# A change to a kernel

A Trainium2 kernel in Tile. Each change is traced through the code before it is run; then its result is given, and at the end why.

## The inputs

From the reference program:

~~~python
D_MODEL = 2048
BATCH = 1
SEQ = 256
DEPTH = 1
MLA_HEADS = 8
MLA_Q_RANK = 512
MLA_KV_RANK = 256
MLA_NOPE_DIM = 128
MLA_ROPE_DIM = 64
MLA_QK_DIM = MLA_NOPE_DIM + MLA_ROPE_DIM
MLA_V_DIM = 128
MLA_WIDTH = MLA_HEADS * MLA_V_DIM
ROPE_THETA = 10000.0
Q_BLOCK = 128
NEG_INF = -1e30
GLA_HEADS = 4
GLA_VALUE_DIM = D_MODEL // 2
GLA_KEY_DIM = GLA_VALUE_DIM // 2
GLA_HEAD_K = GLA_KEY_DIM // GLA_HEADS
GLA_HEAD_V = GLA_VALUE_DIM // GLA_HEADS
GLA_GATE_RANK = 16
GLA_GATE_TAU = 16.0
GLA_CHUNK = 64
MIX_WIDTH = MLA_WIDTH + GLA_VALUE_DIM
IN_SPLITS = (MLA_Q_RANK, MLA_KV_RANK, MLA_ROPE_DIM,
             GLA_KEY_DIM, GLA_KEY_DIM, GLA_VALUE_DIM, GLA_GATE_RANK, GLA_VALUE_DIM)
IN_COLS = sum(IN_SPLITS)
D_FF = -(-8 * D_MODEL // (3 * 256)) * 256
N_MOD = 6
RMS_EPS = 1e-6
N_META = 16
HEAD_DIM = 128
FOX_HEADS = 6
FOX_W = FOX_HEADS * HEAD_DIM
DIFF_HEADS = 4
DIFF_QK = 64
DIFF_V = 128
DIFF_W = DIFF_HEADS * DIFF_V
CONV_CH = 768
CONV_WIDTH = 31
D_FF_2 = 5632
O_FQ = 0
def setup_inputs(seed=0):
    out = dict(first_inputs(seed))
    for name, value in second_inputs(seed + 1).items():
        if name != "x":
            out[name + "_2"] = value
    return out
def setup_inputs(seed=0):
    import zlib
    import numpy as np
    out = dict(_drawn_inputs(seed))
    spreads = {}
    factors = {'g_pre_mix': 2.675,
     'g_post_mix': 3.994,
     'g_q': 8.0,
     'g_kv': 5.933,
     'g_gla': 13.775,
     'g_pre_ffn': 4.081,
     'g_post_ffn': 16.978,
     'b_f_2': 48.255,
     'lam_q1_2': 200.0,
     'lam_k1_2': 4.9,
     'lam_q2_2': 33.472,
     'lam_k2_2': 20.035,
     'g_sub_2': 53.874,
     'b_dw_2': 22.354,
     'ln_b_2': 119.866,
     'ln_g_2': 44.708,
     'g_pre_mix_2': 3.128,
     'g_post_mix_2': 12.417,
     'g_pre_ffn_2': 3.314,
     'g_post_ffn_2': 14.428}
    for name, (base, spread) in spreads.items():
        noise = np.random.default_rng([zlib.crc32(name.encode()), seed]).standard_normal(out[name].shape)
        drawn = base * np.exp(spread * noise) if base else spread * noise
        out[name] = __import__('jax').numpy.asarray(drawn.astype(out[name].dtype))
    for name, factor in factors.items():
        out[name] = (out[name] * factor).astype(out[name].dtype)
    return out
~~~

## The kernel

This version passes the check below. Parts that the changes do not touch are left out, as marked.

~~~python
import math
from collections import deque
from contextlib import ExitStack, contextmanager
import numpy as np
import concourse.bacc as bacc
import concourse.bass as bass
import concourse.tile as tile
from concourse import mybir
from concourse.bass_utils import run_bass_kernel_spmd
F32 = mybir.dt.float32
F32R = mybir.dt.float32r
BF16 = mybir.dt.bfloat16
I32 = mybir.dt.int32
# ... lines 14 to 18 left out
T = 256
D = 2048
KT = 16
NM = 16
# ... lines 23 to 28 stand in the diff
            3.958120942115784e-09, 1.0231815394945443e-11, 2.1538326678737072e-14)
TWO_PI_12 = (6.28125, 0.0019350051879882812, 3.019813448190689e-07)
MAGIC = 12582912.0
INV_FREQ = np.array([
# ... lines 33 to 39 left out
for _name, _w in (
    ("b_ada", 96), ("g_pre_mix", 16), ("g_post_mix", 16), ("g_pre_ffn", 16), ("g_post_ffn", 16),
# ... lines 42 to 48 stand in the diff
NCOLS = _n
KC = {n: i * 128 for i, n in enumerate(("ident", "tri", "swap", "dup", "swapdup", "mask"))}
# ... lines 51 to 55 left out
def pipe(items, stages, every=1):
# ... lines 57 to 63 left out
class Sides:
    def __init__(self):
        self.q = deque()
    def add(self, gen):
        self.q.append(gen)
    def pump(self, n=1):
        while n and self.q:
            try:
                next(self.q[0])
                n -= 1
            except StopIteration:
                self.q.popleft()
    def drain(self):
# ... lines 77 to 83 stand in the diff
        self.ctx = ctx
        self.cp = pool("const", 1)
        self.bp = pool("big", 1)
        self.wp = pool("wsplit", self.PIECES)
# ... lines 88 to 92 left out
        self.items, self.next_dma, self.next_item = [], 0, 0
        self.used, self.raws, self.cur = {}, {}, None
# ... lines 95 to 100 stand in the diff
        return f"{s}_{self.n}"
    @contextmanager
    def phase(self, h2=0, h1=0, f=False, raw=0, own=None):
# ... lines 104 to 118 left out
        for k, v in old.items():
            setattr(self, k, v)
        if raw:
            del self.raw_pools[own or "rawx"]
# ... lines 123 to 130 stand in the diff
    def h1(self, shape, dt=F32, s="h1"):
        return self.p1.tile(shape, dt, tag="h1", name=self.nm(s))
    def sm(self, shape, dt=F32, s="sm"):
        return self.sp.tile(shape, dt, tag="sm", name=self.nm(s))
    def const(self, shape, dt=F32, s="c", pool=None):
        return (pool or self.cp).tile(shape, dt, name=self.nm(s), tag=self.nm(s))
    def own(self, shape, dt=F32, s="own"):
        return self.const(shape, dt, s, self.pc)
    def ps(self, s="ps"):
        return self.pp.tile([128, 512], F32, tag="ps", name=self.nm(s))
    def col(self, name, i=0, n=1):
        o, w = COLS[name]
        return self.cols[:, o + i:o + i + n]
# ... lines 144 to 152 stand in the diff
                return
            pool, bufs = self.raw_pools[key]
            if self.used.get(key, 0) >= bufs:
                return
            self.used[key] = self.used.get(key, 0) + 1
            self.next_dma += 1
            n = ap.shape[1]
            raw = pool.tile([128, 2048], F32, tag="raw", name=self.nm("raw"))
            self.nc.sync.dma_start(raw[:, :n], ap)
            self.raws[j] = raw
    def split_next(self):
        nc = self.nc
        while self.cur is None:
# ... lines 166 to 171 stand in the diff
            if kind == "ada":
# ... lines 173 to 178 stand in the diff
        n = left.pop(0)
        hi = self.wp.tile([128, 1024], F32R, tag="whi", name=self.nm("whi"))
        lo = self.wp.tile([128, 1024], F32R, tag="wlo", name=self.nm("wlo"))
# ... lines 182 to 184 left out
        if not left:
            self.cur = None
# ... lines 187 to 200 stand in the diff
            f()
    def gemv(self, raw, v, j):
        c = v * 16 + j
        self.nc.vector.scalar_tensor_tensor(out=raw, in0=raw, scalar=1.0, in1=self.csilu, op0=ALU.mult,
# ... lines 205 to 211 stand in the diff
            if v == 5:
                self.nc.vector.tensor_tensor(out=self.mod2, in0=self.ada[:, 80:96],
                                             in1=self.col("g_post_ffn", 0, 16), op=ALU.mult)
    def ada_bias(self, c, n):
        a = self.ada[:, c:c + n]
        self.nc.vector.tensor_tensor(out=a, in0=a, in1=self.col("b_ada", c, n), op=ALU.add)
    def mm3(self, ps, whi, wlo, xhi, xlo, start, stop, share=False):
        mm = self.nc.tensor.matmul
        mm(ps, whi, xhi, start=start, stop=False, skip_group_check=share)
        mm(ps, whi, xlo, start=False, stop=False, skip_group_check=share)
        mm(ps, wlo, xhi, start=False, stop=stop, skip_group_check=share)
    def split_hi_lo(self, dst, src, W, eng=None):
        self.nc.scalar.copy(dst[:, 0, :W], src)
        self.nc.vector.tensor_tensor(out=dst[:, 1, :W], in0=src, in1=dst[:, 0, :W].bitcast(F32), op=ALU.subtract)
    def rstd_from(self, ps, W, n, eps, out=None):
        nc = self.nc
        r = self.h1([128, W], s="rstd") if out is None else out
        nc.scalar.activation(r, ps, AF.Sqrt, scale=1.0 / n, bias=self.eps[eps])
        nc.vector.reciprocal(r, r)
# ... lines 231 to 253 stand in the diff
        self.add_w(I["w_in2_last"], (1024, 1024))
# ... lines 255 to 262 stand in the diff
        for i, it in enumerate(self.items[lo:hi]):
            out.append(it)
            want = (i + 1) * len(adas) // n
            out += adas[done:want]
            done = want
        self.items[lo:hi] = out
    def setup(self):
# ... lines 270 to 288 stand in the diff
            nc.vector.memset(t, e)
# ... lines 290 to 396 stand in the diff
        nc.vector.scalar_tensor_tensor(out=t, in0=xk, scalar=gcol, in1=rstd, op0=ALU.mult, op1=ALU.mult)
        h = (self.h2 if heap else self.hh)([128, 2, L], F32R, s="h")
        if shift is None:
            self.split_hi_lo(h, t, W)
        else:
            nc.scalar.activation(h[:, 0, :W], t, AF.Identity, bias=shift)
            nc.vector.scalar_tensor_tensor(out=h[:, 1, :W], in0=t, scalar=shift, in1=h[:, 0, :W].bitcast(F32),
                                           op0=ALU.add, op1=ALU.subtract)
        return h
# ... lines 406 to 414 left out
    def ntile2(self, outs, hs, W, offs, pump=None, lead=None):
# ... lines 416 to 420 left out
        for k in range(0, KT, 8 // m):
            hi, lo, _ = self.take()
            for i in range(8 // m):
                for t, (ps, w, off) in enumerate(zip(outs, W, offs)):
                    c = slice((i * m + t) * 128, (i * m + t) * 128 + 128)
                    h = hs[k + i]
                    self.mm3(ps[:, :w], hi[:, c], lo[:, c], h[:, 0, off:off + w], h[:, 1, off:off + w],
                             start=(k + i == 0), stop=(k + i == KT - 1))
            if pump:
# ... lines 430 to 474 stand in the diff
        res = []
        for lo, hi, nfeat in ((0, 4, 512), (4, 6, 256)):
            st = self.ps("cst")
            for i in range(lo, hi):
                sq = self.h1([128, W], s="sq")
# ... lines 480 to 483 left out
        for lo, hi, nfeat, st in res:
# ... lines 485 to 490 left out
    def m_uk(self, sides):
        nc = self.nc
        for n in range(8):
            if n % 4 == 0:
                hi, lo, _ = self.take()
            if n % 2 == 0:
                ps = self.ps("kn")
            p = ps[:, (n % 2) * 256:(n % 2) * 256 + 256]
            for k in range(2):
                c = slice(((n % 4) * 2 + k) * 128, ((n % 4) * 2 + k) * 128 + 128)
# ... lines 501 to 507 stand in the diff
        pss = [[self.ps("vm"), self.ps("vm")], [self.ps("vm"), self.ps("vm")]]
        for k in range(2):
            hi, lo, _ = self.take()
# ... lines 511 to 525 left out
    def m_uq(self, sides, j):
        nc = self.nc
        for n in range(3):
            ps = self.ps("uq")
            for k in range(4):
                i = n * 4 + k
                if i % 6 == 0:
                    hi, lo, _ = self.take()
                c = slice((i % 6) * 128, (i % 6) * 128 + 128)
# ... lines 535 to 541 stand in the diff
                t = self.h1([128, T], s="q")
                nc.scalar.copy(t, ps[:, :T])
                t1 = self.h1([128, T], s="qc")
                nc.vector.tensor_tensor(out=t1, in0=t, in1=self.cos, op=ALU.mult)
                def fin(t=t, t1=t1):
                    p = self.ps("sw")
                    nc.tensor.matmul(p[:, :T], self.swap, t, start=True, stop=True)
                    nc.vector.tensor_tensor(out=t, in0=p[:, :T], in1=self.sin, op=ALU.mult)
                    nc.vector.tensor_tensor(out=t1, in0=t1, in1=t, op=ALU.add)
                    self.qr[j] = t1
                self.deferred.append(fin)
            sides.pump(1)
            if n == 0:
# ... lines 555 to 562 stand in the diff
        self.krot = self.h1([128, T], s="krot")
        t = self.h1([128, T], s="krs")
        nc.vector.tensor_tensor(out=self.krot, in0=p[:, 0:T], in1=self.cos, op=ALU.mult)
# ... lines 566 to 588 left out
    def gla(self):
# ... lines 590 to 618 left out
        def st2(h):
# ... lines 620 to 626 left out
            at = self.attn_bufs[h % 2]
# ... lines 628 to 630 left out
            nc.scalar.copy(kd[:, 0:128], ps[:, 256:384])
            nc.scalar.copy(kd[0:64, 128:256], ps[0:64, 384:512])
# ... lines 633 to 639 stand in the diff
            outs = [pa[:, 0:256], pb[:, 0:256], pa[:, 256:512]]
            for n in range(3):
                p = slice((n % 2) * 64, (n % 2) * 64 + 64)
                nc.tensor.matmul(outs[n], d["kd"][p, (n // 2) * 128:(n // 2) * 128 + 128], vslice(n, h),
                                 start=True, stop=True)
            st = [self.h1([128, 256], s="state") for _ in range(3)]
# ... lines 646 to 650 left out
        def st4(h):
            d = S.pop(h)
            ps = self.ps("go")
            mm = nc.tensor.matmul
# ... lines 655 to 661 stand in the diff
                       skip_group_check=True)
            ss = self.sm([128, 2], s="gss")
            og = self.h2([128, 512], s="og")
# ... lines 665 to 674 left out
    def gla_out(self):
        nc = self.nc
        S = {}
        def s0(h):
            og = self.gla_o[h]
# ... lines 680 to 686 stand in the diff
            for v in range(2):
# ... lines 688 to 695 left out
    def mla(self):
        nc = self.nc
        sc = 192 ** -0.5
        mm = nc.tensor.matmul
        S = {}
# ... lines 701 to 707 stand in the diff
            mm(ps[:, 128:384], qn[:, 128:256], kn, start=True, stop=False)
            mm(ps[:, 128:384], qr[r, 128:256], kr[r, :], start=False, stop=False)
            mm(ps[:, 256:384], self.identb, self.maskb, start=False, stop=True)
# ... lines 711 to 756 left out
    def out_proj_a(self, sides, src, W):
        order = ORDER1 if W == T else ORDER2
        self.pss = [self.ps("o") for _ in range(4)]
        self.half(src, order[:8], W, True, sides)
        for s in sides:
            s.drain()
    def half(self, src, ks, W, first, sides=()):
# ... lines 764 to 776 left out
    def out_proj_b(self, src, W, gain):
        order = ORDER1 if W == T else ORDER2
        self.f = self.fp.tile([128, KT, HQ], F32, name=self.nm("f"), tag="f")
        self.gain = gain
        self.half(src, order[8:], W, False)
        hs = [src[i] for i in order]
        for n in range(4, KT):
            ps = self.ps("o")
            self.ntile(ps[:, :W], hs, W)
            self.evac_f(ps, n, W, True, True)
# ... lines 787 to 805 left out
        st = self.ps("st")
# ... lines 807 to 814 left out
    def residual(self, W, off, stats, gain, shift=None):
        nc = self.nc
        Wx, o = stats
        rstd = self.post_norm(W)
        self.h = [None] * KT
        st = self.ps("st2")
# ... lines 821 to 845 left out
    def final(self):
        rstd = self.post_norm(T)
        for k in range(0, KT, 2):
            self.add_residual(k, T, NM, rstd)
            self.nc.sync.dma_start(self.out[:, k:k + 2, :], self.x[:, k:k + 2, NM:L])
    def ffn_items(self, pre):
        I = self.I
# ... lines 853 to 859 left out
    def ffn_core(self, conv, gain, lead):
# ... lines 861 to 865 left out
        for pi, (j0, nj) in enumerate(PARTS):
            hid = []
            pend = []
            def finish():
                for v in pend:
                    t = self.hid()
                    self.split_hi_lo(t, v, T)
                    hid.append(t)
                pend.clear()
            def evac(j, pg, pu):
# ... lines 876 to 914 left out
            for n in range(KT):
                ps = self.ps("d")
# ... lines 917 to 922 stand in the diff
            self.nc.sync.dma_start(self.dbg[name], ap)
    def in_proj2_first(self, lead):
        self.first = [self.ps("p2") for _ in range(4)]
# ... lines 926 to 931 left out
        def pump():
            tick[0] += 1
            if tick[0] % 2:
                self.sa.pump(1)
            self.sb.pump(1)
# ... lines 937 to 953 left out
        ps = self.ps("p2")
# ... lines 955 to 976 left out
        kind, i = what
# ... lines 978 to 997 left out
        elif kind in ("fq", "dq"):
# ... lines 999 to 1002 left out
        elif kind in ("fk", "dk"):
# ... lines 1004 to 1067 left out
        st = self.ps("mu")
# ... lines 1069 to 1073 left out
        st = self.ps("var")
# ... lines 1075 to 1081 left out
        rstd = self.rstd_from(st[:, :HQ], HQ, 768, 1e-6)
# ... lines 1083 to 1097 left out
        mm = nc.tensor.matmul
        q, k, v = self.u["fq", h], self.u["fk", h], self.u["fv", h]
        e = self.ident[0:6, h:h + 1]
        ps = self.ps("fs")
# ... lines 1102 to 1138 left out
        mm = nc.tensor.matmul
        ps = self.ps("fo")
# ... lines 1141 to 1164 left out
        mm = nc.tensor.matmul
# ... lines 1166 to 1187 left out
        mm = nc.tensor.matmul
# ... lines 1189 to 1309 left out
    def run(self):
# ... lines 1311 to 1313 left out
        mod, gf, mod2 = [self.const([128, 16], s="mod") for _ in range(3)]
# ... lines 1315 to 1321 stand in the diff
                with self.phase(h1=12):
                    v.tensor_tensor(out=mod, in0=self.ada[:, 32:48], in1=self.col("g_post_mix", 0, 16), op=ALU.mult)
                    self.out_proj_b(self.o, T, at(mod))
                    self.o = None
                with self.phase(h2=16, h1=12):
# ... lines 1327 to 1329 left out
                    self.split_hi_lo(shift, self.ada[:, 48:64], 16)
                    self.ffn_core(False, at(mod2), self.residual(T, NM, (T, NM), at(gf), shift))
                with self.phase(h1=12):
# ... lines 1333 to 1350 stand in the diff
    return t if k_order is None else t[:, :, k_order]
def cols_of(v):
    return v.reshape(-1, 128).T
# ... lines 1354 to 1374 left out
def layouts(i):
    f = np.float32
    a = {}
    a["x"] = i["x"][0].T.reshape(16, 128, 256).transpose(1, 0, 2)
    a["meta"] = i["meta_tokens_2"].T.reshape(16, 128, 16).transpose(1, 0, 2)
# ... lines 1380 to 1389 stand in the diff
    uqs = []
    for j in range(4):
        rope = np.concatenate([uq[:, 2 * j, 128:], uq[:, 2 * j + 1, 128:]], 1)
# ... lines 1393 to 1398 left out
    base = dict(fq=0, fk=768, fv=1536, dq=2310, dk=2822, dv=3334, ca=3846, cg=4614)
# ... lines 1400 to 1413 left out
    def put(name, v):
        o, n = COLS[name]
        cols[:, o:o + n] = v.reshape(128, n)
    for n in ("b_ada", "g_pre_mix", "g_post_mix", "g_pre_ffn", "g_post_ffn", "g_q", "g_kv", "g_pre_mix_2",
              "g_post_mix_2", "g_pre_ffn_2", "g_post_ffn_2", "g_sub_2", "b_dw_2", "ln_g_2", "ln_b_2"):
# ... lines 1419 to 1424 stand in the diff
    p = np.arange(128)
    kc = np.zeros((128, 6, 128), f)
    kc[p, 0, p] = 1
# ... lines 1428 to 1439 left out
    I = {}
    for name, v in arrays.items():
        I[name] = nc.dram_tensor(f"in_{name}", list(v.shape), mybir.dt.from_np(v.dtype), kind="ExternalInput").ap()
# ... lines 1443 to 1456 left out
~~~

## The check

Each version is built for the chip and then run in the instruction-level simulator with its race detector on. The run must end, and the outputs must be finite and agree with the reference within bounds. A version can fail by a data race, a semaphore race, a deadlock, NaN or inf, wrong values, a read of memory that it has not written, or a refusal by the build. The simulator fills memory that was never written with NaN and refuses most reads of bytes that still belong to an earlier tile. Tile gives a tile its slot at its first write; tiles of one tag take their slots in the order in which the code first writes them, while other ready work may be reordered; a deadlock over slots is found when the kernel is built.

## Change 1, to the kernel above

~~~diff
--- before.py
+++ after.py
@@ -23,6 +23,8 @@
 L = T + NM
 HQ = L - 14
 FF = 44
+PE_ADA = (4, 3)
+CHUNKS = ((0, 2), (2, 6), (6, 10), (10, 16))
 PARTS = ((0, 15), (15, 15), (30, 14))
 NEG = -1.0e30
 TWO_PI_7 = (6.25, 0.03271484375, 0.000469207763671875, 1.2516975402832031e-06,
@@ -42,7 +44,7 @@
     ("g_q", 4), ("g_kv", 2),
     ("g_pre_mix_2", 16), ("g_post_mix_2", 16), ("g_pre_ffn_2", 16), ("g_post_ffn_2", 16),
     ("g_sub_2", 1), ("w_dw_2", 186), ("b_dw_2", 6), ("ln_g_2", 6), ("ln_b_2", 6), ("w_ffn_conv_2", 132),
-    ("inv_freq", 1), ("rope_sign", 1),
+    ("inv_freq", 1), ("c", 16), ("rope_sign", 1),
 ):
     COLS[_name] = (_n, _w)
     _n += _w
@@ -77,7 +79,7 @@
         while self.q:
             self.pump(1)
 class Kernel:
-    RAW, PIECES = 4, 3
+    RAW, PIECES = 4, 4
     def __init__(self, nc, tc, ctx, I, out, dbg=None):
         self.nc, self.tc, self.I, self.out, self.dbg = nc, tc, I, out, dbg
         pool = lambda name, bufs, **kw: ctx.enter_context(tc.tile_pool(name=name, bufs=bufs, **kw))
@@ -95,6 +97,9 @@
         self.ready = deque()
         self.deferred = []
         self.yp = None
+        self.dma_limit = 1 << 30
+        self.n_ready = 0
+        self.pending_ada, self.take_no, self.ada_due = None, 0, 0
         self.rx = self.const([128, L], s="rx")
     def nm(self, s):
         self.n += 1
@@ -123,8 +128,6 @@
     def h2(self, shape, dt=F32, s="h2"):
         return self.p2.tile(shape, dt, tag="h2", name=self.nm(s))
     def hid(self):
-        if self.yp:
-            return self.ytile()
         return self.h2([128, 2, T], F32R, s="hid")
     def hh(self, shape, dt=F32R, s="hh"):
         return self.hp.tile(shape, dt, tag="hh", name=self.nm(s))
@@ -144,9 +147,11 @@
     def add_w(self, ap, pieces, pool="raw"):
         self.items.append(("w", ap, pieces, pool))
     def ada_item(self, v, j, pool="raw"):
+        if v in PE_ADA:
+            return ("rows", self.I["w_ada_rows"][PE_ADA.index(v), j], (v, j), pool)
         return ("ada", self.I["w_ada"][v, j], (v, j), pool)
     def issue_dma(self):
-        while self.next_dma < len(self.items):
+        while self.next_dma < min(len(self.items), self.dma_limit):
             j = self.next_dma
             _, ap, _, key = self.items[j]
             if key not in self.raw_pools:
@@ -166,6 +171,8 @@
             if self.next_item == len(self.items):
                 return False
             j = self.next_item
+            if j not in self.raws:
+                return False
             self.next_item += 1
             kind, ap, info, key = self.items[j]
             raw = self.raws.pop(j)
@@ -173,6 +180,8 @@
                 self.gemv(raw, *info)
                 self.used[key] -= 1
                 self.issue_dma()
+            elif kind == "rows":
+                self.ready.append((raw, info, key))
             else:
                 self.cur = [raw, list(info), 0, key]
         raw, left, o, key = self.cur
@@ -187,14 +196,59 @@
             self.used[key] -= 1
             self.issue_dma()
         self.ready.append((hi, lo, n))
+        self.n_ready += 1
         return True
     def fill(self):
-        while len(self.ready) < self.PIECES - 1 and self.split_next():
+        while self.n_ready < self.PIECES - 1 and self.split_next():
             pass
     def take(self):
+        self.rows()
+        while not self.n_ready:
+            self.split_next()
+            self.rows()
         p = self.ready.popleft()
+        self.n_ready -= 1
         self.fill()
+        self.take_no += 1
+        if self.pending_ada and self.take_no >= self.ada_due:
+            self.finish_ada()
         return p
+    def rows(self):
+        mm = self.nc.tensor.matmul
+        while self.ready and isinstance(self.ready[0][1], tuple):
+            raw, (v, j), key = self.ready.popleft()
+            last = j == (15 if v > 0 else 3)
+            if j == 0:
+                self.pa = self.ps("pa")
+            for g in range(4):
+                mm(self.pa[32 * g:32 * g + 32, :], self.c32[:, j if v > 0 else 4 * j + g, :],
+                   raw[:, 512 * g:512 * g + 512], start=(j == 0), stop=last, skip_group_check=True)
+            self.used[key] -= 1
+            self.issue_dma()
+            if last:
+                self.nc.scalar.copy(self.arows, self.pa)
+                def fin(v=v):
+                    ps = self.ps("pa2")
+                    n, c = (4, v * 16) if v > 0 else (1, -4 * v)
+                    for i in range(4):
+                        mm(ps[:, i:4 * n:4], self.arows[:, i * 128:i * 128 + 128],
+                           self.ident[:, 0:128:32] if v > 0 else self.ones[:, 0:1],
+                           start=(i == 0), stop=True, skip_group_check=True)
+                    self.nc.vector.tensor_tensor(out=self.ada[:, c:c + 4 * n], in0=ps[:, 0:4 * n],
+                                                 in1=self.col("b_ada", c, 4 * n), op=ALU.add)
+                self.pending_ada = fin
+                self.ada_due = self.take_no + 2
+    def finish_ada(self):
+        if self.pending_ada:
+            self.pending_ada()
+            self.pending_ada = None
+    def gemv_first(self):
+        while self.items[self.next_item][0] == "ada":
+            _, _, info, key = self.items[self.next_item]
+            self.gemv(self.raws.pop(self.next_item), *info)
+            self.next_item += 1
+            self.used[key] -= 1
+            self.issue_dma()
     def flush(self):
         d, self.deferred = self.deferred, []
         for f in d:
@@ -205,7 +259,7 @@
                                             op1=ALU.mult, accum_out=self.ada[:, c:c + 1])
         if self.startup:
             self.ada_bias(c, 1)
-            if v == 0:
+            if v == 0 or j >= 8:
                 self.group_ready(j)
         elif j == 15:
             self.ada_bias(v * 16, 16)
@@ -231,23 +285,48 @@
         return r
     def plan(self):
         I = self.I
-        for k in range(16):
-            self.items += [self.ada_item(1, k, "start"), self.ada_item(0, k, "start")]
-            self.add_w(I["w_in_t"][k], (1024, 896), "start")
+        self.prog = []
+        rest, base = [], 0
+        for c, (k0, k1) in enumerate(CHUNKS):
+            slots = 2 * (k1 - k0)
+            done = 0
+            def share(i):
+                nonlocal done
+                while done < len(rest) * (i + 1) // slots:
+                    done += 1
+                    self.put_g2(rest[done - 1])
+            for k in range(k0, k1):
+                self.items.append(self.ada_item(1, k, "start"))
+                share(2 * (k - k0))
+                if k < 8:
+                    self.items.append(self.ada_item(0, k, "start"))
+                if 3 <= k < 11:
+                    q, i = divmod(k + 5, 4)
+                    self.items.append(("rows", I["w_shift"][q - 2, i], (-q, i), "start"))
+                share(2 * (k - k0) + 1)
+                self.add_w(I["w_g1"][k], (896,))
+                self.prog.append(("g1", k))
+            n = 3 * (k1 - k0) // 2
+            rest = [(c, i, base + i) for i in range(n)]
+            base += n
+        self.n_main = len(self.prog)
         lo = len(self.items)
-        for i in range(4):
-            for q in range(4):
-                self.add_w(I["w_vr"][i, q], (1024, 1024))
+        for it in rest:
+            self.put_g2(it)
         self.add_w(I["w_uk"], (1024, 1024))
         self.add_w(I["w_uv"], (1024, 1024))
         for j in range(4):
             self.add_w(I["w_uq"][j], (768, 768))
         for n in range(16):
             self.add_w(I["w_out"][n], (1024, 1024))
-        self.mix_ada(lo, len(self.items) - 1, (2, 4, 3))
+        both = [self.ada_item(v, j) for j in range(16) for v in (2, 4)]
+        both += [self.ada_item(3, j) for j in range(16)]
+        late = len(self.items) - 14
+        self.spread(late, len(self.items) - 1, both[36:])
+        self.spread(lo, late, both[:36])
         n = len(self.items)
         self.ffn_items("")
-        self.mix_ada(n + 2, n + 28, (5,))
+        self.spread(n + 2, n + 28, [self.ada_item(5, j) for j in range(16)])
         for i in range(21):
             for c in range(2):
                 self.add_w(I["w_in2"][i, c], (1024, 1024))
@@ -255,8 +334,11 @@
         for n in range(KT):
             self.add_w(I["w_out2"][n], (1024, 1024))
         self.ffn_items("2")
-    def mix_ada(self, lo, hi, vs):
-        adas = [self.ada_item(v, j) for v in vs for j in range(16)]
+    def put_g2(self, it):
+        c, i, j = it
+        self.add_w(self.I["w_g2"][j], (1024, 1024))
+        self.prog += [("g2", c, 2 * i), ("g2", c, 2 * i + 1)]
+    def spread(self, lo, hi, adas):
         n = hi - lo
         out = []
         done = 0
@@ -270,19 +352,11 @@
         nc, I = self.nc, self.I
         nc.sync.dma_start(self.csilu, I["c"].partition_broadcast(128))
         self.x = self.bp.tile([128, KT, L], F32, name="xres", tag="xres")
-        for g in range(4):
-            nc.sync.dma_start(self.x[:, 4 * g:4 * g + 4, NM:L], I["x"][:, 4 * g:4 * g + 4, :])
         self.cols = self.const([128, NCOLS], s="cols")
         nc.scalar.dma_start(self.cols, I["cols"])
-        kc = self.const([128, 6 * 128], s="kc")
-        nc.scalar.dma_start(kc, I["kc"])
-        k = lambda n: kc[:, KC[n]:KC[n] + 128]
-        self.ident, self.tri, self.swap, self.dup, self.swapdup = (
-            k("ident"), k("tri"), k("swap"), k("dup"), k("swapdup"))
+        nc.vector.memset(self.c32, 0.0)
         self.ones = self.const([128, 128], s="ones")
         nc.vector.memset(self.ones, 1.0)
-        self.identb = self.const([128, 128], BF16, s="identb")
-        self.maskb = self.const([128, 128], BF16, s="maskb")
         self.eps = {}
         for e in (1e-6, 1e-5):
             t = self.const([128, 1], s="eps")
@@ -290,107 +364,189 @@
             self.eps[e] = t
         self.halfpi = self.const([128, 1], s="halfpi")
         nc.vector.memset(self.halfpi, math.pi / 2)
+        self.ada = self.const([128, 96], s="ada")
+        nc.scalar.activation(self.csilu, self.csilu, AF.Silu)
+        nc.scalar.activation(self.c32[:, :, 0], self.col("c", 0, 16), AF.Silu)
+    def load_x(self):
+        for g in range(4):
+            self.nc.sync.dma_start(self.x[:, 4 * g:4 * g + 4, NM:L], self.I["x"][:, 4 * g:4 * g + 4, :])
+    def load_consts(self):
+        nc, I = self.nc, self.I
+        nc.scalar.dma_start(self.pos_i, I["positions"].partition_broadcast(128))
+        kc = self.const([128, 6 * 128], s="kc")
+        nc.scalar.dma_start(kc, I["kc"])
+        k = lambda n: kc[:, KC[n]:KC[n] + 128]
+        self.ident, self.tri, self.swap, self.dup, self.swapdup = (
+            k("ident"), k("tri"), k("swap"), k("dup"), k("swapdup"))
         self.bf = self.const([128, 1], s="bf")
         nc.scalar.dma_start(self.bf[0:6, :], I["b_f_2"])
         nc.scalar.dma_start(self.x[:, :, 0:NM], I["meta"])
-        nc.scalar.activation(self.csilu, self.csilu, AF.Silu)
-        nc.vector.tensor_copy(self.identb, self.ident)
-        nc.vector.tensor_copy(self.maskb, k("mask"))
-        self.ada = self.const([128, 96], s="ada")
+        nc.scalar.dma_start(self.wgu[64:81, :], I["wgu"])
+        nc.scalar.dma_start(self.ggla, I["g_gla"].partition_broadcast(128))
+        self.identb = self.const([128, 128], BF16, s="identb")
+        self.maskb = self.const([128, 128], BF16, s="maskb")
+        self.mask = k("mask")
     def rope_tables(self):
         nc = self.nc
         v = nc.vector
-        nc.scalar.dma_start(self.wgu[64:81, :], self.I["wgu"])
-        nc.scalar.dma_start(self.ggla, self.I["g_gla"].partition_broadcast(128))
-        self.pos_i = self.h1([128, T], I32, s="posi")
-        nc.scalar.dma_start(self.pos_i, self.I["positions"].partition_broadcast(128))
+        self.cos, self.sin = self.cs[:, 0], self.cs[:, 1]
+        v.tensor_copy(self.identb, self.ident)
+        v.tensor_copy(self.maskb, self.mask)
+        yield
         r = self.h1([128, T], s="ang")
         k1 = self.h1([128, T], s="k1")
         k0 = self.h1([128, T], s="k0")
         v.tensor_copy(r, self.pos_i)
+        yield
         v.tensor_scalar(out=r, in0=r, scalar1=self.col("inv_freq"), scalar2=None, op0=ALU.mult)
         yield
         v.tensor_scalar(out=k0, in0=r, scalar1=1.0 / (2 * math.pi), scalar2=None, op0=ALU.mult)
+        yield
         v.tensor_scalar(out=k1, in0=k0, scalar1=1.0 / 4096, scalar2=MAGIC, op0=ALU.mult, op1=ALU.add)
+        yield
         v.tensor_scalar(out=k1, in0=k1, scalar1=MAGIC, scalar2=None, op0=ALU.subtract)
+        yield
         v.scalar_tensor_tensor(out=k0, in0=k1, scalar=-4096.0, in1=k0, op0=ALU.mult, op1=ALU.add)
+        yield
         v.tensor_scalar(out=k0, in0=k0, scalar1=MAGIC, scalar2=MAGIC, op0=ALU.add, op1=ALU.subtract)
         yield
         for c in TWO_PI_7:
             v.scalar_tensor_tensor(out=r, in0=k1, scalar=-4096.0 * c, in1=r, op0=ALU.mult, op1=ALU.add)
+            yield
             v.scalar_tensor_tensor(out=r, in0=k0, scalar=-c, in1=r, op0=ALU.mult, op1=ALU.add)
             yield
         v.tensor_scalar(out=k0, in0=r, scalar1=1.0 / (2 * math.pi), scalar2=MAGIC, op0=ALU.mult, op1=ALU.add)
+        yield
         v.tensor_scalar(out=k0, in0=k0, scalar1=MAGIC, scalar2=None, op0=ALU.subtract)
+        yield
         for c in TWO_PI_12:
             v.scalar_tensor_tensor(out=r, in0=k0, scalar=-c, in1=r, op0=ALU.mult, op1=ALU.add)
+            yield
         v.tensor_scalar(out=r, in0=r, scalar1=3.1415925, scalar2=-3.1415925, op0=ALU.min, op1=ALU.max)
         yield
-        self.cos = self.own([128, T], s="cos")
-        self.sin = self.own([128, T], s="sin")
         nc.scalar.activation(k1, r, AF.Abs)
+        yield
         nc.scalar.activation(self.sin, r, AF.Sin)
+        yield
         nc.scalar.activation(self.cos, k1, AF.Sin, bias=self.halfpi, scale=-1.0)
+        yield
         v.tensor_scalar(out=self.sin, in0=self.sin, scalar1=self.col("rope_sign"), scalar2=None, op0=ALU.mult)
         yield
     def block1(self):
         nc = self.nc
         x, W = self.x, T
-        self.startup = True
-        with self.phase(h1=12, raw=7, own="start"):
-            st = self.ps("st")
-            for k in range(KT):
-                sq = self.h1([128, W], s="sq")
-                nc.scalar.activation(sq, x[:, k, NM:L], AF.Square)
-                nc.tensor.matmul(st[:, :W], self.ones, sq, start=(k == 0), stop=(k == KT - 1))
-            rstd = self.rstd_from(st[:, :W], W, D, 1e-6)
-            self.h = [None] * KT
-            gs = self.own([128, 16], s="gs")
-            def group_ready(k):
-                nc.vector.scalar_tensor_tensor(out=gs[:, k:k + 1], in0=self.ada[:, 16 + k:17 + k], scalar=1.0,
-                                               in1=self.col("g_pre_mix", k), op0=ALU.add, op1=ALU.mult)
-                self.h[k] = self.make_h(x[:, k, NM:L], rstd, gs[:, k:k + 1], W, self.ada[:, k:k + 1])
-            self.group_ready = group_ready
-            self.fill()
-            banks = [self.ps("qk") for _ in range(8)]
-            for k in range(KT):
-                for p in range(2):
-                    hi, lo, n = self.take()
-                    for i in range(n // 128):
-                        t = 8 * p + i
-                        c = slice(i * 128, i * 128 + 128)
-                        self.mm3(banks[t // 2][:, (t % 2) * 256:(t % 2) * 256 + 256], hi[:, c], lo[:, c],
-                                 self.h[k][:, 0, :W], self.h[k][:, 1, :W],
-                                 start=(k == 0 and t % 2 == 0), stop=(k == KT - 1), share=True)
-            self.startup = False
         sides = Sides()
-        with self.phase(h2=20, h1=13, own="mix1"):
-            self.tmp = self.own([128, KT, T], s="scratch")
-            self.qg = [self.tmp[:, i] for i in range(4)]
-            self.kg = [self.tmp[:, 4 + i] for i in range(4)]
-            self.kn = [self.tmp[:, 8 + i] for i in range(8)]
+        with self.phase(own="mix1"):
+            self.kq = self.own([128, 8, T], s="kq")
+            self.qg = [self.kq[:, i] for i in range(4)]
+            self.kg = [self.kq[:, 4 + i] for i in range(4)]
+            self.vr = [self.own([128, 512], s="vr") for _ in range(8)]
             self.wgu = self.own([128, 512], s="wgu")
             self.ggla = self.own([128, 256], s="ggla")
-            self.o = [None] * 16
-            self.vg, self.gr = {}, {}
-            self.qn, self.qr = {}, {}
-            sides.add(self.mla_pre(banks))
-            for i in range(4):
-                nc.scalar.copy(self.tmp[:, 2 * i:2 * i + 2].rearrange("p a b -> p (a b)"), banks[3 + i])
-            self.kra = self.h1([128, T], s="kra")
-            nc.vector.memset(self.kra[64:128, :], 1.0)
-            nc.scalar.copy(self.kra[0:80, :], banks[7][0:80, :T])
-            sides.add(self.rope_tables())
-            sides.add(self.gate())
-            for what in "vr":
-                for g in range(2):
-                    self.vr(sides, g, what)
-            self.m_uk(sides)
-            self.m_uv(sides)
-            sides.add(self.mla())
-            for j in range(4):
-                self.m_uq(sides, j)
-            self.out_proj_a([sides], self.o, T)
+            self.cs = self.own([128, 2, T], s="cs")
+            with self.phase(h1=12, raw=3, own="start"):
+                self.load_x()
+                self.pos_i = self.h1([128, T], I32, s="posi")
+                self.load_consts()
+                self.dma_limit = 1 << 30
+                self.issue_dma()
+                rope = self.rope_tables()
+                self.startup = True
+                self.early = []
+                self.group_ready = self.early.append
+                self.gemv_first()
+                st = self.ps("st")
+                for k in range(KT):
+                    sq = self.h1([128, W], s="sq")
+                    nc.scalar.activation(sq, x[:, k, NM:L], AF.Square)
+                    nc.tensor.matmul(st[:, :W], self.ones, sq, start=(k == 0), stop=(k == KT - 1))
+                rstd = self.rstd_from(st[:, :W], W, D, 1e-6)
+                self.h = [None] * KT
+                gs = self.own([128, 16], s="gs")
+                def group_ready(k):
+                    nc.vector.scalar_tensor_tensor(out=gs[:, k:k + 1], in0=self.ada[:, 16 + k:17 + k], scalar=1.0,
+                                                   in1=self.col("g_pre_mix", k), op0=ALU.add, op1=ALU.mult)
+                    self.h[k] = self.make_h(x[:, k, NM:L], rstd, gs[:, k:k + 1], W, self.ada[:, k:k + 1])
+                for k in self.early:
+                    group_ready(k)
+                self.group_ready = group_ready
+                self.fill()
+                self.g1 = [self.ps("g1") for _ in range(4)]
+                for it in self.prog[:self.n_main]:
+                    self.step(it)
+                    next(rope, None)
+                for _ in rope:
+                    pass
+                self.startup = False
+            with self.phase(h2=13, h1=13, own="mix1b"):
+                self.kn = {}
+                self.o = [None] * 16
+                self.qn, self.qr = {}, {}
+                sides.add(self.mla_pre())
+                self.kra = self.h1([128, T], s="kra")
+                nc.vector.memset(self.kra[64:128, :], 1.0)
+                nc.scalar.copy(self.kra[0:80, :], self.g1[3][0:80, :T])
+                sides.add(self.gate())
+                for it in self.prog[self.n_main:]:
+                    self.step(it)
+                    sides.pump(1)
+                self.h = None
+                sides.add(self.gla())
+                sides.add(self.gla_out())
+                self.m_uk(sides)
+                self.m_uv(sides)
+                sides.add(self.mla())
+                for j in range(4):
+                    self.m_uq(sides, j)
+                self.out_proj_a([sides], self.o, T)
+    def step(self, it):
+        hi, lo, n = self.take()
+        if it[0] == "g1":
+            k = it[1]
+            h = self.h[k]
+            for t in range(7):
+                c = slice(t * 128, t * 128 + 128)
+                self.mm3(self.g1[t // 2][:, (t % 2) * 256:(t % 2) * 256 + 256], hi[:, c], lo[:, c],
+                         h[:, 0, :T], h[:, 1, :T], start=(k == 0 and t % 2 == 0), stop=(k == KT - 1), share=True)
+            return
+        _, c, p = it
+        k0, k1 = CHUNKS[c]
+        g, q = divmod(p, (k1 - k0) // 2)
+        if q == 0:
+            self.g2 = [self.ps("g2") for _ in range(2)]
+        for b in range(2):
+            ps = self.g2[b]
+            for j in range(2):
+                k = k0 + 2 * q + j
+                h = self.h[k]
+                first, last = k == k0, k == k1 - 1
+                if g < 2:
+                    for t in range(2):
+                        w = slice(j * 512 + (2 * b + t) * 128, j * 512 + (2 * b + t) * 128 + 128)
+                        self.mm3(ps[:, t * 256:t * 256 + 256], hi[:, w], lo[:, w], h[:, 0, :T], h[:, 1, :T],
+                                 start=(first and t == 0), stop=last, share=True)
+                else:
+                    mm = self.nc.tensor.matmul
+                    w = slice(j * 512, j * 512 + 512)
+                    t = slice(b * 128, b * 128 + 128)
+                    mm(ps, h[:, 0, t], hi[:, w], start=first, stop=False)
+                    mm(ps, h[:, 0, t], lo[:, w], start=False, stop=False)
+                    mm(ps, h[:, 1, t], hi[:, w], start=False, stop=last)
+            if last:
+                self.gather(c, g, b, ps)
+    def gather(self, c, g, b, ps):
+        nc = self.nc
+        t = self.vr[2 * g - 4 + b] if g >= 2 else self.kq[:, 4 * g + 2 * b:4 * g + 2 * b + 2].rearrange(
+            "p a b -> p (a b)")
+        if c == 0:
+            nc.scalar.copy(t, ps)
+        else:
+            nc.vector.tensor_tensor(out=t, in0=ps, in1=t, op=ALU.add)
+        if c == len(CHUNKS) - 1 and g >= 4:
+            nc.scalar.activation(t, t, AF.Silu)
+            g2 = self.ggla.unsqueeze(1).to_broadcast([128, 2, 256])
+            t3 = t.rearrange("p (a b) -> p a b", a=2)
+            nc.vector.tensor_tensor(out=t3, in0=t3, in1=g2, op=ALU.mult)
     def make_h(self, xk, rstd, gcol, W, shift=None, heap=False):
         nc = self.nc
         t = self.h1([128, W], s="hx")
@@ -430,45 +586,13 @@
                 pump()
             if lead:
                 next(lead, None)
-    def vr(self, sides, g, what):
-        nc = self.nc
-        ps = [self.ps(what) for _ in range(2)]
-        for q in range(8):
-            hi, lo, _ = self.take()
-            for j in range(2):
-                k = 2 * q + j
-                c = slice(j * 512, j * 512 + 512)
-                for b in range(2):
-                    t = slice(b * 128, b * 128 + 128)
-                    mm = nc.tensor.matmul
-                    mm(ps[b], self.h[k][:, 0, t], hi[:, c], start=(k == 0), stop=False)
-                    mm(ps[b], self.h[k][:, 0, t], lo[:, c], start=False, stop=False)
-                    mm(ps[b], self.h[k][:, 1, t], hi[:, c], start=False, stop=(k == KT - 1))
-            sides.pump(1)
-        for b in range(2):
-            t = self.h2([128, 512], s=what)
-            if what == "v":
-                nc.scalar.copy(t, ps[b])
-                self.vg[b, g] = t
-            else:
-                nc.scalar.activation(t, ps[b], AF.Silu)
-                g2 = self.ggla.unsqueeze(1).to_broadcast([128, 2, 256])
-                t3 = t.rearrange("p (a b) -> p a b", a=2)
-                nc.vector.tensor_tensor(out=t3, in0=t3, in1=g2, op=ALU.mult)
-                self.gr[b, g] = t
-        if what == "v" and g == 1:
-            sides.add(self.gla())
-        if what == "r" and g == 1:
-            self.h = None
-            sides.drain()
-            sides.add(self.gla_out())
-    def mla_pre(self, banks):
+    def mla_pre(self):
         nc = self.nc
         W = T
         tiles = []
         for i in range(3):
             t = self.h2([128, 512], s="cqraw")
-            (nc.vector.tensor_copy if i % 2 else nc.scalar.copy)(t, banks[i])
+            (nc.vector.tensor_copy if i % 2 else nc.scalar.copy)(t, self.g1[i])
             tiles.append(t)
         raw = [tiles[i // 2][:, (i % 2) * 256:(i % 2) * 256 + 256] for i in range(6)]
         self.cq, self.ckv = [], []
@@ -501,7 +625,9 @@
                 self.mm3(p, hi[:, c], lo[:, c], self.ckv[k][:, 0, :T], self.ckv[k][:, 1, :T],
                          start=(k == 0), stop=(k == 1))
             if n % 2:
-                nc.scalar.copy(self.tmp[:, 7 + n:9 + n].rearrange("p a b -> p (a b)"), ps)
+                t = self.hh([128, 2, L], F32, s="kn")
+                nc.scalar.copy(t[:, :, :T], ps.rearrange("p (a b) -> p a b", a=2))
+                self.kn[n - 1], self.kn[n] = t[:, 0, :T], t[:, 1, :T]
                 sides.pump(1)
     def m_uv(self, sides):
         nc = self.nc
@@ -535,7 +661,9 @@
                 self.mm3(ps[:, :T], hi[:, c], lo[:, c], self.cq[k][:, 0, :T], self.cq[k][:, 1, :T],
                          start=(k == 0), stop=(k == 3))
             if n < 2:
-                t = self.tmp[:, 2 * j + n]
+                if n == 0:
+                    qn = self.hh([128, 2, L], F32, s="qn")
+                t = qn[:, n, :T]
                 nc.scalar.copy(t, ps[:, :T])
                 self.qn[2 * j + n] = t
             else:
@@ -555,8 +683,6 @@
                 self.flush()
     def gate(self):
         nc = self.nc
-        while not hasattr(self, "cos"):
-            yield
         p = self.ps("krot")
         nc.tensor.matmul(p[:, 0:T], self.dup[0:64, :], self.kra[0:64, :], start=True, stop=True)
         nc.tensor.matmul(p[:, T:2 * T], self.swapdup[0:64, :], self.kra[0:64, :], start=True, stop=True)
@@ -633,7 +759,7 @@
             d["at"], d["kd"] = at, kd
         def vslice(n, h):
             p = slice((n % 2) * 64, (n % 2) * 64 + 64)
-            return self.vg[n // 2, h // 2][p, (h % 2) * 256:(h % 2) * 256 + 256]
+            return self.vr[(h // 2) * 2 + n // 2][p, (h % 2) * 256:(h % 2) * 256 + 256]
         def st3(h):
             d = S[h]
             pa, pb = self.ps("ds"), self.ps("ds2")
@@ -655,7 +781,7 @@
             hc = slice((h % 2) * 256, (h % 2) * 256 + 256)
             for b in range(2):
                 o = ps[:, b * 256:b * 256 + 256]
-                mm(o, d["at"][:, b, :], self.vg[b, h // 2][:, hc], start=True, stop=True, skip_group_check=True)
+                mm(o, d["at"][:, b, :], self.vr[(h // 2) * 2 + b][:, hc], start=True, stop=True, skip_group_check=True)
                 for n in ((1,) if b == 0 else (2, 3)):
                     p = slice((n % 2) * 64, (n % 2) * 64 + 64)
                     mm(o[p, :], d["qd"][:, n * 64:n * 64 + 64], d["st"][n - 1], start=False, stop=True,
@@ -680,7 +806,7 @@
             for b in range(2):
                 s = slice(b * 256, b * 256 + 256)
                 nc.vector.tensor_tensor(out=og[:, s], in0=og[:, s],
-                                        in1=self.gr[b, h // 2][:, (h % 2) * 256:(h % 2) * 256 + 256], op=ALU.mult)
+                                        in1=self.vr[4 + (h // 2) * 2 + b][:, (h % 2) * 256:(h % 2) * 256 + 256], op=ALU.mult)
         def s1(h):
             og = self.gla_o.pop(h)
             ps = self.ps("gt")
@@ -701,7 +827,7 @@
         def st0(h):
             ps = self.ps("sc")
             r = slice((h % 2) * 64, (h % 2) * 64 + 64)
-            qn, kn, qr, kr = self.qn[h], self.kn[h], self.qr[h // 2], self.krot
+            qn, kn, qr, kr = self.qn.pop(h), self.kn.pop(h), self.qr[h // 2], self.krot
             mm(ps[:, 0:128], qn[:, 0:128], kn[:, 0:128], start=True, stop=False)
             mm(ps[:, 0:128], qr[r, 0:128], kr[r, 0:128], start=False, stop=False)
             mm(ps[:, 0:128], self.identb, self.maskb, start=False, stop=True)
@@ -917,6 +1043,9 @@
                 self.ntile(ps[:, :T], hid, T)
                 self.evac_f(ps, n, T, pi == 0, pi == len(PARTS) - 1)
     def ytile(self):
+        if self.h is None:
+            return self.hh([128, 2, L], s="y")
+        self.ny = getattr(self, "ny", 0) + 1
         return self.yp.tile([128, 2, L], F32R, tag="y", name=self.nm("y"))
     def dump(self, name, ap):
         if self.dbg is not None and name in self.dbg:
@@ -1315,7 +1444,10 @@
         self.mod2 = mod2
         at = lambda t, o=0: (lambda k: t[:, o + k:o + k + 1])
         with self.tc.tile_pool(name="csilu", bufs=1) as cs:
-            self.csilu = cs.tile([128, D], F32, name="csilu")
+            self.csilu = cs.tile([128, D], F32, name="csilu", tag="csilu")
+            self.c32 = cs.tile([128, 16, 32], F32, name="c32", tag="c32")
+            self.arows = cs.tile([128, 512], F32, name="arows", tag="arows")
+            self.dma_limit = 2
             self.setup()
             self.block1()
             with self.phase(f=True):
@@ -1333,18 +1465,20 @@
                     self.dump("x1", self.x)
                     self.in_proj2_first(self.residual(T, NM, (L, 0), lambda k: self.col("g_pre_mix_2", k)))
                     self.dump("x2", self.x)
-        with self.tc.tile_pool(name="y", bufs=16) as self.yp:
+        with self.tc.tile_pool(name="y", bufs=10) as self.yp:
             with self.phase(h2=12, h1=24, own="mix2"):
                 self.lambda_()
                 self.in_proj2()
                 self.out_proj_a([self.sa, self.sb], self.y, HQ)
-            with self.phase(f=True, h1=14):
-                g = lambda n: (lambda k: self.col(n, k))
-                self.out_proj_b(self.y, HQ, g("g_post_mix_2"))
-                self.y = None
-                self.ffn_core(True, g("g_post_ffn_2"), self.residual(HQ, 14, (HQ, 14), g("g_pre_ffn_2")))
-                self.dump("h2a", self.x)
-                self.final()
+            g = lambda n: (lambda k: self.col(n, k))
+            with self.phase(f=True):
+                with self.phase(h1=14):
+                    self.out_proj_b(self.y, HQ, g("g_post_mix_2"))
+                    self.y = None
+                with self.phase(h2=10, h1=14):
+                    self.ffn_core(True, g("g_post_ffn_2"), self.residual(HQ, 14, (HQ, 14), g("g_pre_ffn_2")))
+                    self.dump("h2a", self.x)
+                    self.final()
 def tiles_of(w, k_order=None):
     K, N = w.shape
     t = w.reshape(K // 128, 128, N // 128, 128).transpose(2, 1, 0, 3)
@@ -1380,10 +1514,14 @@
     a["c"] = i["c"]
     a["positions"] = i["positions"]
     a["w_ada"] = i["w_ada"][0].T.reshape(6, 16, 128, 2048)
+    a["w_shift"] = i["w_ada"][0][:, 1024:2048].reshape(4, 4, 128, 2, 512).transpose(3, 0, 2, 1, 4).reshape(2, 4, 128, 2048)
+    a["w_ada_rows"] = i["w_ada"][0].reshape(16, 128, 6, 2048).transpose(2, 0, 1, 3)[list(PE_ADA)]
     w = i["w_in"][0]
     cq, ckv, kr, qg, kg, vg, ag, rg = np.split(w, np.cumsum((512, 256, 64, 512, 512, 1024, 16)), axis=1)
-    a["w_in_t"] = np.concatenate([cq, ckv, qg, kg, kr, ag, ag, ag, ag], 1).reshape(16, 128, 1920)
-    a["w_vr"] = np.concatenate([vg, rg], 1).reshape(4, 4, 128, 4, 512).transpose(3, 0, 2, 1, 4).reshape(4, 4, 128, 2048)
+    a["w_g1"] = np.concatenate([cq, ckv, kr, ag, ag, ag, ag], 1).reshape(16, 128, 896)
+    g2 = np.concatenate([qg, kg, vg, rg], 1).reshape(16, 128, 6, 512)
+    a["w_g2"] = np.concatenate([g2[k0:k1].transpose(2, 0, 1, 3).reshape(-1, 128, 512) for k0, k1 in CHUNKS]
+                               ).reshape(24, 4, 128, 512).transpose(0, 2, 1, 3).reshape(24, 128, 2048)
     a["w_uk"] = tiles_of(i["w_uk"][0]).transpose(1, 0, 2, 3).reshape(128, 2048)
     a["w_uv"] = i["w_uv"][0].reshape(2, 128, 1024).transpose(1, 0, 2).reshape(128, 2048)
     uq = i["w_uq"][0].reshape(512, 8, 192)
@@ -1419,6 +1557,7 @@
         put(n, cols_of(i[n][0]))
     put("w_dw_2", i["w_dw_2"][0].reshape(31, 6, 128).transpose(2, 1, 0))
     put("w_ffn_conv_2", i["w_ffn_conv_2"][0].reshape(3, FF, 128).transpose(2, 1, 0))
+    put("c", cols_of(i["c"][0]))
     put("inv_freq", np.tile(INV_FREQ, 4))
     put("rope_sign", np.tile(np.repeat(np.array([-1, 1], f), 32), 2))
     a["cols"] = cols
~~~

### Trace

1. The hunks, in order.
- `PE_ADA`, `CHUNKS`, and a 16-column `c` entry in `cols`.
- `PIECES` 3→4: `whi`/`wlo` slots.
- New counters `dma_limit`, `n_ready`, `pending_ada`, `take_no`, `ada_due`.
- `hid()` loses its `ytile` branch and always uses tag `h2`.
- `ada_item`, `issue_dma`, `split_next`, `take`, `rows`, `finish_ada`, `gemv_first`: modulation vectors 4, 3 and half of 0 go through PE, PSUM tiles `pa`/`pa2`, SBUF `c32`, `arows`.
- `gemv`: `group_ready` also for v=1, j>=8.
- `plan`, `put_g2`, `spread`: new weight order.
- `setup`, `load_x`, `load_consts`, `rope_tables`, `block1`, `step`, `gather`: chunked projections into `kq`, `vr`.
- `vr()` removed; `mla_pre`, `m_uk`, `m_uq`, `gate`, `gla`, `gla_out`, `mla` use the new buffers; `kn`, `qn` go to tag `hh`.
- `ytile` uses `hh` once `self.h` is None.
- `run`: `y` pool 16→10; the last phase is split, its second half with `h2=10`.
- Host layouts `w_shift`, `w_ada_rows`, `w_g1`, `w_g2`, `c`.

2. Is the PE modulation algebra right? For v=4, `w_ada_rows` tile j holds inputs 128j+p against 2048 outputs. `c32[:, j, :]` is [128, 32], zero except column 0. The product goes to partitions 32g..32g+31, so row 32g holds outputs 512g..512g+511 and the other rows hold zeros. `ident[:, 0:128:32]` picks rows 0, 32, 64, 96, and `ps[:, i:16:4]` receives output 512g+128i+m at column 4g+i. That is column 16v+4g+i of `ada`. For the shift half, `c32[:, 4*j+g]` matches `w_shift`'s i,g split, and the ones column sums four partial rows into `ada[:, 4q:4q+4]`, q=2,3. Values are right.

3. Do the flags survive in `pa` and `pa2`? The Trainium skill's PSUM page says a first matmul clears the bank only over the quadrants it writes, so four g groups in four quadrants of one bank are independent. In `pa2` only i=0 starts; columns i=1..3 find clear bits and overwrite. The copy to `arows` reads all 128 rows, each written by the 32-wide outputs. Closed.

4. Is `ada[:, 8:16]` written in the code before `make_h` reads it as `shift`? Number the weight pieces by take. The list runs g1_0, g1_1, g1_2, g2#0 (two pieces), g1_3, and so on. Row item (-2,3) stands before piece 13, so `rows()` pops it at the start of take 13 with `take_no`=12, making `ada_due`=14. Take 14 runs `fin`. Item ada(1,8) stands before piece 21, and `fill` holds three pieces, so it is processed during take 18. Row item (-3,3) precedes piece 29: due 30, while ada(1,12) precedes piece 35 and is met at take 32. Both writes come first. Closed.

5. Can `pending_ada` be overwritten, or the last `fin` be lost? The two shift groups are 16 takes apart. v=4 ends in `both[:36]`, and v=3 ends just before `w_out[15]`: with n=13 the twelfth item falls after `w_out[14]`. `w_out[15]` has two pieces; the second take reaches `ada_due`, before `ada[:, 48:64]` is split. Closed.

6. Pieces: `take` pops one and `fill` makes a third ready, so four `whi` slots are live at most, equal to `PIECES`. `take` calls `rows()` before the `while not self.n_ready` loop and again after each `split_next` in it; this empties leading row items, which frees their raw slots, so it proceeds.

7. Does `w_g2` match `step`? Tiles in a chunk are ordered g*nk+k, four to an item, two to a piece, so piece p holds tiles 2p and 2p+1. `divmod(p, nk/2)` gives g and q, with k=k0+2q+j. Chunk 0 has nk=2, six pieces, q always 0. Chunk 3 has nk=6, 18 pieces. `gather` copies for c=0 and adds later, so no unwritten read. `vr[2*g-4+b]` gives v in 0..3 and r in 4..7, as `vslice` and `gla_out` index them.

8. PSUM in the start phase: four `g1`, two `g2`, one `pa` make 7 banks; a new pair's second tile waits for the previous `gather`, already issued in code. `pa2` comes after the matching `pa` is copied. No excess. Banks held by the left-out `gla` and `mla` stages cannot be counted.

9. `hh` now also takes four `kn`, four `qn` and late `y` tiles; the pool's count is left out, so no finding rests there.

10. Where do the second feed-forward's hidden tiles go? `ffn_core` runs `for pi, (j0, nj) in enumerate(PARTS)` with `PARTS = ((0, 15), (15, 15), (30, 14))`, for `conv` True as well. `finish` does `t = self.hid()`, `self.split_hi_lo(t, v, T)`, `hid.append(t)`, so part 0 collects 15 tiles. Then `for n in range(KT)` calls `self.ntile(ps[:, :T], hid, T)`, and each of 16 outputs reads the whole list. All 15 must be live together.

11. Before the change, in this phase, `hid` returned `self.ytile()` from a pool of 16: 15 fit. Now `hid` returns `self.h2([128, 2, T], ...)`, one 2 KiB tile per slot of tag `h2`. The first block's phase has `h2=16`, which holds its 15 hidden tiles and shows the same need. The final phase is `with self.phase(h2=10, h1=14)`. Could the ten `y` slots supply the other five? `hid` no longer touches `yp`, and `ny` is counted but read nowhere printed. Could a slot be reused early? Tile 0's last reader is the matmul group for n=15.

12. By hand: hidden tiles 0..9 take slots 0..9. Tile 10's first write, the `nc.scalar.copy` in `split_hi_lo`, needs a slot freed. The earliest release waits for the down-projection of n=15 to read tile 0. That matmul follows groups n=0..14 and the same output's chain includes tile 10, which has no slot. Tile 10 waits on the matmul and the matmul on tile 10. Other `h2` use in the phase would only reduce the ten.

13. Weighing: the early PE modulation path, riskiest in its `ada` ordering, closes with takes 14 and 30 ahead of 18 and 32. The space total cannot be formed from the printed lines. The slot cycle over `h2` is independent of schedule and is found when the kernel is built, before any value is computed. The forecast is a deadlock in the second feed-forward.

Verdict before the run: it deadlocks (chance of passing: 6 in 100).

### Result

The version deadlocked.

~~~text
DeadlockException: Deadlock detected!
Tile hid_2746_19457 (needed by I-19458, InstTensorCopy from kernel.py::278) is waiting for a slot of tag 'h2' of pool 'heap2_2521' (bufs=10); all of that tag's slots are held by hid_2601_18275, hid_2602_18278, hid_2618_18409, hid_2634_18540, hid_2650_18671, hid_2666_18802, hid_2682_18933, hid_2698_19064, hid_2714_19195, hid_2730_19326.
Tile raw_2754_19476 (needed by I-19477, InstDMACopy from kernel.py::166) is waiting for a slot of tag 'raw' of pool 'raw' (bufs=4); all of that tag's slots are held by raw_2722_19214, raw_2727_19272, raw_2738_19345, raw_2743_19403.
If the tiles on a line above must be live at the same time, raise bufs= for their tag or give some of them another tag.
  line 1592, in kernel: build(nc, arrays)
  line 1587, in build: with tile.TileContext(nc) as tc, ExitStack() as ctx, tc.manual_schedule():
~~~

## Trying a fix

Steps 10 to 12 found this fault. The message's `hid_2746_19457` is the eleventh tile, and the ten named holders fill `heap2_2521` (bufs=10). The second line, four `raw` slots held, is likely backlog. One repair is to supply five more slots; the ten idle `y` slots can.

~~~diff
--- before.py
+++ after.py
@@ -100,4 +100,5 @@
         self.dma_limit = 1 << 30
         self.n_ready = 0
+        self.n_hid = 0
         self.pending_ada, self.take_no, self.ada_due = None, 0, 0
         self.rx = self.const([128, L], s="rx")
@@ -129,4 +130,8 @@
         return self.p2.tile(shape, dt, tag="h2", name=self.nm(s))
     def hid(self):
+        if self.yp and self.y is None:
+            self.n_hid += 1
+            if self.n_hid % 2:
+                return self.yp.tile([128, 2, L], F32R, tag="y", name=self.nm("hid"))
         return self.h2([128, 2, T], F32R, s="hid")
     def hh(self, shape, dt=F32R, s="hh"):
~~~

Alternation gives the parts 8, 7 and 7 tiles in `y` and 7, 8 and 7 in `h2`, each under ten. The old `y` tiles are last read by `out_proj_b`, before `ffn_core`. No pool grows, and the test on `self.y` leaves the mixing phase alone. The remaining risk is a fault that the deadlock hid: an SBUF total, a left-out user of these slots, or wrong values in the new startup. A pass is the likelier outcome. Chance of passing: 77 in 100.

The patched version passed the check.

The run confirms that the deadlock is gone and that no later fault was behind it in this check; the patched version was not run on a chip. It cures the fault: the hidden tiles now have slots under two tags, at most eight of one part under either, and no added order. The change's `y` pool of 10 and `h2=10` stay; what goes is only `hid` taking `h2` alone in that phase. That `self.y` is not None throughout the mixing phase rests on left-out lines.

## Why change 1 failed

The rule, from the code and the message, is that tiles of one tag live at once may not exceed its `bufs`. Before the change, the second feed-forward's hidden tiles came from the 16-slot `y` pool through `if self.yp: return self.ytile()`, which covered the 15 of a part. In the first block `h2=16` does the same.

On a chip. The build stops while the instructions are being ordered, so no program exists and nothing reaches a chip.

The trace in hindsight. The forecast was right, and by the true cause. Steps 10 to 12 decided it.

One small false word, in step 11: `ny` "read nowhere printed". `getattr(self, "ny", 0) + 1` reads it, though only to count, so the conclusion stands.

Step 8 rests on the unprinted `bufs` of the pool behind `ps`, step 9 left `hh` open, and step 13 could form no space total. The deadlocked build computed no values. The patched version keeps those parts and passed, so neither the slots, the space nor the values of steps 2 to 7 hid a second fault in that run.

To carry over. When a change moves tiles from one pool or tag to another, recount for every phase how many are live together, here the longest entry of `PARTS`, against the new tag's slots in that phase.
